# A change to a kernel

A Trainium2 kernel in Tile for eight cores. Each change is traced through the code before it is run; then its result is given, and at the end why.

## The inputs

From the reference program:

~~~python
D_MODEL = 1024
BATCH = 1
SEQ = 512
DEPTH = 2
CONV_CH = D_MODEL // 4
CONV_WIDTH = 31
MOBA_HEADS = 4
MOBA_HEAD_DIM = D_MODEL // 16
MOBA_WIDTH = MOBA_HEADS * MOBA_HEAD_DIM
MOBA_BLOCK = 256
MOBA_TOPK = 3
MOBA_Q_CHUNK = 64
GLA_HEADS = 4
GLA_WIDTH = D_MODEL // 2
GLA_DV = GLA_WIDTH // GLA_HEADS
GLA_DK = GLA_DV // 2
GLA_GATE_RANK = 16
GLA_TAU = 16.0
GLA_CHUNK = 32
MIX_WIDTH = CONV_CH + MOBA_WIDTH + GLA_WIDTH
D_FF = 2816
FFN_CONV_WIDTH = 3
NORM_EPS = 1e-6
NEG_INF = -1e30
COL_A = 2 * CONV_CH
COL_B = 3 * MOBA_WIDTH
COL_C_Q = GLA_HEADS * GLA_DK
COL_C_K = GLA_HEADS * GLA_DK
COL_C_V = GLA_WIDTH
COL_C_G = GLA_GATE_RANK
COL_C_R = GLA_WIDTH
COL_C = COL_C_Q + COL_C_K + COL_C_V + COL_C_G + COL_C_R
IN_COLS = COL_A + COL_B + COL_C
kernel_name = "hybrid_conformer_moba_gla_convffn"
_drawn_inputs = setup_float32
def setup_float32(seed: int = 0) -> dict:
    key = jax.random.key(0)
    ks = jax.random.split(key, 20)
    f32 = jnp.float32
    n = lambda k, shape, s: jax.random.normal(k, shape, f32) * s
    return {
        "x": n(ks[0], (BATCH, SEQ, D_MODEL), 1.0),
        "norm_mix_g": 1.0 + n(ks[1], (DEPTH, D_MODEL), 0.05),
        "w_in": n(ks[2], (DEPTH, D_MODEL, IN_COLS), D_MODEL ** -0.5),
        "conv_w": n(ks[3], (DEPTH, CONV_WIDTH, CONV_CH), CONV_WIDTH ** -0.5),
        "conv_b": n(ks[4], (DEPTH, CONV_CH), 0.02),
        "conv_ln_g": 1.0 + n(ks[5], (DEPTH, CONV_CH), 0.05),
        "conv_ln_b": n(ks[6], (DEPTH, CONV_CH), 0.02),
        "moba_out_g": 1.0 + n(ks[7], (DEPTH, MOBA_WIDTH), 0.05),
        "gla_gate_w": n(ks[8], (DEPTH, GLA_GATE_RANK, GLA_HEADS * GLA_DK), GLA_GATE_RANK ** -0.5),
        "gla_gate_b": n(ks[9], (DEPTH, GLA_HEADS * GLA_DK), 0.1),
        "gla_out_g": 1.0 + n(ks[10], (DEPTH, GLA_WIDTH), 0.05),
        "w_out": n(ks[11], (DEPTH, MIX_WIDTH, D_MODEL), MIX_WIDTH ** -0.5),
        "norm_ffn_g": 1.0 + n(ks[12], (DEPTH, D_MODEL), 0.05),
        "ffn_w_up": n(ks[13], (DEPTH, D_MODEL, 2 * D_FF), D_MODEL ** -0.5),
        "ffn_conv_w": n(ks[14], (DEPTH, FFN_CONV_WIDTH, 2 * D_FF), FFN_CONV_WIDTH ** -0.5),
        "ffn_conv_b": n(ks[15], (DEPTH, 2 * D_FF), 0.02),
        "ffn_w_down": n(ks[16], (DEPTH, D_FF, D_MODEL), D_FF ** -0.5),
        "final_g": 1.0 + n(ks[17], (D_MODEL,), 0.05),
    }
def setup_float32(seed=0):
    import zlib
    import numpy as np
    out = dict(_drawn_inputs(seed))
    spreads = {}
    factors = {'conv_b': 3.122, 'conv_ln_b': 5.706, 'ffn_conv_b': 2.952}
    for name, (base, spread) in spreads.items():
        noise = np.random.default_rng([zlib.crc32(name.encode()), seed]).standard_normal(out[name].shape)
        drawn = base * np.exp(spread * noise) if base else spread * noise
        out[name] = __import__('jax').numpy.asarray(drawn.astype(out[name].dtype))
    for name, factor in factors.items():
        out[name] = (out[name] * factor).astype(out[name].dtype)
    return out
def setup_inputs():
    return {k: jnp.asarray(v).astype(jnp.bfloat16) for k, v in setup_float32(0).items()}
~~~

## The kernel

This version passes the check below. Parts that the changes do not touch are left out, as marked.

~~~python
import ml_dtypes
import numpy as np
import concourse.bass as bass
from concourse import mybir
ALL = ("core_a", "core_b", "hbm")
PAIR = ("core_a", "core_b")
T = 256
EPS = 1e-6
LEAD = 1e4
def input_shard_spec():
    return {
        "norm_ffn_g": (None, ALL),
        "final_g": (ALL,),
        "conv_w": (None, None, ALL),
        "conv_b": (None, ALL),
        "conv_ln_g": (None, ALL),
        "conv_ln_b": (None, ALL),
        "gla_gate_w": (None, None, PAIR),
        "gla_gate_b": (None, PAIR),
        "w_out": (None, None, ALL),
        "ffn_w_down": (None, None, ALL),
    }
def _tables():
    p = np.arange(128)
    ident = np.eye(128)
    ones = np.ones((128, 128))
    cmask = np.where(p[None, :] <= p[:, None], 0.0, -1e30)
    gmask = ((p[:, None] // 32 == p[None, :] // 32) & (p[:, None] <= p[None, :])).astype(float)
    kmask = (p[:, None] // 32 == np.arange(4)[None, :]).astype(float)
    rep = (p[:, None] % 32 == np.arange(32)[None, :]).astype(float)
    return np.concatenate([ident, ones, cmask, gmask, kmask, rep], axis=1).astype(ml_dtypes.bfloat16)
def _ftables():
    t = np.arange(T)
    sm = np.broadcast_to((t % 32 != 0).astype(float), (128, T))
    es = np.where(np.arange(128) < 64, -1.0 / 16, 1.0 / 16)[:, None]
    mh = np.full((128, 4), -0.5)
    km = (np.arange(128)[:, None] // 32 == np.arange(4)[None, :]).astype(float)
    return np.concatenate([sm, es, mh, km], axis=1).astype(np.float32)
class VAP:
    def __init__(self, root, chain, rep):
        self.root, self.chain, self.rep = root, chain, rep
    def __getitem__(self, key):
        return VAP(self.root, self.chain + [("__getitem__", (key,), {})], self.rep[key])
    def _do(self, name, a, k):
        return VAP(self.root, self.chain + [(name, a, k)], getattr(self.rep, name)(*a, **k))
    def rearrange(self, *a, **k):
        return self._do("rearrange", a, k)
    def unsqueeze(self, *a):
        return self._do("unsqueeze", a, {})
    def to_broadcast(self, *a):
        return self._do("to_broadcast", a, {})
    def real(self):
        ap = self.root.view(self.root.bank)
        for name, a, k in self.chain:
            ap = getattr(ap, name)(*a, **k)
        return ap
class VT:
    def __init__(self, banks, shape, dtype, bf):
        self.banks, self.shape, self.dtype, self.bf = banks, shape, dtype, bf
        self.bank = None
        self.todo = 0
        self.ops = []
    def view(self, b):
        n = 1
        for s in self.shape[1:]:
            n *= s
        t = self.banks[b][:]
        if self.dtype == self.bf:
            t = t.bitcast(self.bf)
        t = t[0 : self.shape[0], 0:n]
        if len(self.shape) == 3:
            t = t.rearrange("p (a b) -> p a b", a=self.shape[1])
        return t
    def __getitem__(self, key):
        return VAP(self, [], self.view(0))[key]
class Op:
    def __init__(self, idx):
        self.idx = idx
        self.alts = []
        self.reads, self.writes = [], []
        self.preds, self.succs = set(), []
        self.vts = []
        self.table = None
        self.dma = 0.0
        self.lat = 0.0
        self.after = 0.0
        self.eng = None
        self.issued = 0.0
        self.prio = 0.0
        self.boost = 0.0
        self.lead = 0.0
        self.done = None
def _fsize(ap):
    n = 1
    for s in ap.shape[1:]:
        n *= s
    return n
class Rec:
    ENG = ("PE", "DVE", "ACT", "Pool", "SP")
    def __init__(self, nc, engines, mybir):
        self.nc, self.engines = nc, engines
        self.ops = []
        self.lead = 0.0
        self.acc = {}
        self.grp = None
        self.alt = None
        self.bf = mybir.dt.bfloat16
        self.f32 = mybir.dt.float32
        A = mybir.ActivationFunctionType
        self.tables = {A.Softplus: "sp", A.Exp: "et", A.Tanh: "et"}
    def rep(self, ap):
        return ap.rep if isinstance(ap, VAP) else ap
    def box(self, ap):
        r = self.rep(ap)
        key = ("v", id(ap.root)) if isinstance(ap, VAP) else r.tensor.name
        es = 4 if "32" in str(r.dtype) else 2
        (ps, pc), *rest = [list(x) for x in r.ap]
        p0, off = divmod(r.offset, ps)
        starts = [off]
        run = 1
        for s, c in sorted(([s, c] for s, c in rest if s), key=lambda v: v[0]):
            if s == run and len(starts) == 1:
                run *= c
            else:
                starts = [o + s * i for o in starts for i in range(c)]
        m = 0
        for o in starts:
            a, z = o * es // 4, -(-(o + run) * es // 4)
            m |= ((1 << (z - a)) - 1) << a
        return key, (p0, p0 + pc, m)
    def is_ap(self, x):
        return isinstance(x, VAP) or hasattr(x, "tensor")
    def cost(self, eng, m, a, k):
        out = k.get("out", a[0] if a else None)
        aps = [x for x in list(a) + list(k.values()) if self.is_ap(x)]
        n = _fsize(self.rep(out))
        psum = any(isinstance(x, VAP) for x in aps)
        wide = [self.rep(x) for x in aps if _fsize(self.rep(x)) > 4]
        n = max(_fsize(self.rep(x)) for x in aps)
        allbf = all(x.dtype == self.bf for x in wide)
        cols = sum(1 for q in ("scale", "bias", "scalar", "scalar1", "scalar2") if self.is_ap(k.get(q)))
        if eng == "PE":
            rhs = a[2] if m == "matmul" else a[1]
            return max(27.0, 0.513 * (_fsize(self.rep(rhs)) if m == "matmul" else 128))
        if eng == "ACT":
            return (51 if isinstance(k["in_"], VAP) else 94) + 0.833 * n + 93 * (cols + ("accum_out" in k))
        if eng == "DVE":
            if m == "memset":
                return 15 + 0.3 * n
            base = 65.0 + 61 * cols + (65 if "accum_out" in k else 0)
            if m in ("tensor_copy", "tensor_scalar"):
                return base + ((0.52 if allbf else 1.04) if psum else (0.27 if allbf else 0.53)) * n
            if m == "tensor_tensor":
                return base + (0.53 if allbf and not psum else 1.04) * n
            if m == "tensor_tensor_scan":
                return base + 2.02 * n
            return base + 1.04 * n
        if eng == "Pool":
            if m == "memset":
                return 30.0
            if n <= 4:
                return 346 + 159 * n
            return 60 + 2.21 * n + 170 * cols
        return 50.0
    def call(self, eng, m, a, k):
        if self.alt is not None:
            self.alt.append((eng, m, a, k))
            return
        if self.grp is not None:
            self.grp.append((eng, m, a, k))
            return
        return self.add([(eng, [(m, a, k)])])
    def add(self, alts, reads=None, writes=None):
        op = Op(len(self.ops))
        op.lead = self.lead
        for eng, calls in alts:
            op.alts.append((eng, calls, sum(self.cost(eng, m, a, k) for m, a, k in calls)))
        for m, a, k in [x for _, calls in alts for x in calls]:
            if m == "ag":
                op.writes.append(a[0])
                op.reads.append(a[1])
                continue
            for i, x in enumerate(a):
                if self.is_ap(x):
                    (op.writes if i == 0 else op.reads).append(x)
            for n, x in k.items():
                if self.is_ap(x):
                    (op.writes if n in ("out", "accum_out") else op.reads).append(x)
            if alts[0][0] == "ACT" and m == "activation" and k["func"] in self.tables:
                op.table = self.tables[k["func"]]
        for lst, wr in ((op.reads, False), (op.writes, True)):
            for ap in lst:
                r = self.rep(ap)
                if "DRAM" in str(r.space) and not isinstance(ap, VAP):
                    continue
                key, b = self.box(ap)
                hist = self.acc.setdefault(key, [])
                keep = []
                for o, w, hb in hist:
                    ov = b[0] < hb[1] and hb[0] < b[1] and (b[2] & hb[2]) != 0
                    if ov and (w or wr) and o is not op:
                        op.preds.add(o)
                    covered = wr and o is not op and b[0] <= hb[0] and hb[1] <= b[1] and (hb[2] & ~b[2]) == 0
                    if not covered:
                        keep.append((o, w, hb))
                keep.append((op, wr, b))
                self.acc[key] = keep
                if isinstance(ap, VAP) and ap.root not in op.vts:
                    op.vts.append(ap.root)
        for v in op.vts:
            v.ops.append(op)
        self.ops.append(op)
        return op
    def pre(self, dst, done):
        op = Op(len(self.ops))
        op.done = done
        key, b = self.box(dst)
        self.acc.setdefault(key, []).append((op, True, b))
        op.alts = [("SP", [], 0.0)]
        self.ops.append(op)
    def group(self):
        return _Group(self)
    def flex(self, *fns):
        self.alt = []
        for f in fns:
            f()
        alts, self.alt = self.alt, None
        return self.add([(e, [(m, a, k)]) for e, m, a, k in alts])
    def vt(self, shape, dtype):
        return VT(self.banks, shape, dtype, self.bf)
    LAT = {"PE": 197.0, "DVE": 140.0, "ACT": 160.0, "Pool": 80.0, "SP": 60.0}
    KEEP = 0.6
    BIAS = {"DVE": 200.0, "ACT": 0.0, "Pool": 0.0}
    SELF = {"PE": 0.0, "DVE": 127.0, "ACT": 140.0, "Pool": 100.0, "SP": 0.0}
    def schedule(self):
        ops = self.ops
        for o in ops:
            for p in o.preds:
                p.succs.append(o)
            for v in o.vts:
                v.todo += 1
        for o in reversed(ops):
            d = min(x[2] for x in o.alts)
            best = o.lead
            for s in o.succs:
                best = max(best, s.prio)
            o.prio = d + o.lat + o.dma + 100.0 + best
        npred = {o: len(o.preds) for o in ops}
        fin, feng = {}, {}
        free = dict(self.free)
        cur_table = None
        dma_free = self.dma_free
        hw = []
        bank_free = [0.0] * 8
        bank_eng = [None] * 8
        bank_used = [False] * 8
        ready = {e: [] for e in self.ENG}
        rdy = {}
        def push(o):
            for e, _, _ in o.alts:
                ready[e].append(o)
        def data_ready(o, e):
            t = o.after
            for p in o.preds:
                if p.eng == e == "Pool" and o.dma:
                    t = max(t, p.issued)
                elif p.lat or p.dma:
                    t = max(t, fin[p])
                else:
                    t = max(t, fin[p] + (self.SELF[e] if feng[p] == e else self.LAT[feng[p]]))
            return t
        def bank_for(e, n):
            c = sorted((bank_free[b] + (self.SELF[e] if bank_eng[b] == e else self.LAT.get(bank_eng[b], 0.0)), b) for b in range(7) if not bank_used[b])
            return c[:n] if len(c) >= n else None
        left = len(ops)
        seq = []
        for o in ops:
            if o.done is not None:
                fin[o], feng[o] = o.done, "SP"
                o.lat = 1.0
                left -= 1
                for s in o.succs:
                    npred[s] -= 1
        for o in ops:
            if not npred[o] and o.done is None:
                push(o)
        while left:
            best = None
            for e in self.ENG:
                cand = []
                for o in ready[e]:
                    t = max(free[e], data_ready(o, e))
                    need = [v for v in o.vts if v.bank is None]
                    if need:
                        bk = bank_for(e, len(need))
                        if bk is None:
                            continue
                        t = max(t, bk[-1][0])
                    dur = next(d for x, _, d in o.alts if x == e)
                    if e == "ACT" and o.table and o.table != cur_table:
                        t = max(t, free[e] + 1290.0)
                    if e == "SP":
                        if len(hw) >= 8:
                            t = max(t, hw[-8])
                    cand.append((t, dur, o))
                if not cand:
                    continue
                tmin = min(c[0] for c in cand)
                t, dur, o = max((c for c in cand if c[0] <= tmin + 40.0), key=lambda c: (c[2].prio + c[2].boost, -c[2].idx))
                if len(o.alts) > 1:
                    end = t + dur + self.BIAS[e]
                    other = min(max(free[x], data_ready(o, x)) + d + self.BIAS[x] for x, _, d in o.alts if x != e)
                    if other < end:
                        rest = [c for c in cand if c[2] is not o]
                        if not rest:
                            best = min(best, (t + 1e-3, e, o, dur), key=lambda b: b[0]) if best else (t + 1e-3, e, o, dur)
                            continue
                        tmin = min(c[0] for c in rest)
                        t, dur, o = max((c for c in rest if c[0] <= tmin + 40.0), key=lambda c: (c[2].prio + c[2].boost, -c[2].idx))
                if best is None or t < best[0]:
                    best = (t, e, o, dur)
            assert best is not None, "schedule stuck"
            t, e, o, dur = best
            for v in o.vts:
                if v.bank is None:
                    v.bank = bank_for(e, 1)[0][1]
                    bank_used[v.bank] = True
            end = t + dur
            free[e] = end
            if e == "ACT" and o.table:
                cur_table = o.table
            done = end
            o.issued = end
            if o.dma or o.lat:
                s = max(end, dma_free)
                dma_free = s + o.dma
                done = s + o.dma + o.lat
                if e == "SP":
                    hw.append(done)
            fin[o], feng[o] = done, e
            o.start, o.eng, o.end = t, e, done
            for v in o.vts:
                v.todo -= 1
                if not v.todo:
                    bank_used[v.bank] = False
                    bank_free[v.bank], bank_eng[v.bank] = done, e
            for x, _, _ in o.alts:
                ready[x].remove(o)
            for s in o.succs:
                npred[s] -= 1
                if not npred[s]:
                    push(s)
            seq.append(o)
            left -= 1
        self.length = max(fin.values())
        pe = sorted((o for o in seq if o.eng == "PE"), key=lambda o: o.start)
        last = self.free["PE"]
        for o in pe + [None]:
            gap = (o.start if o else last) - last
            for i in range(int(gap * self.KEEP / 131.0)):
                f = Op(-1)
                f.alts, f.eng, f.start = [("PE", [self.idle], 131.0)], "PE", last + 131.0 * i
                seq.append(f)
            if o:
                last = o.start + o.alts[0][2]
        self.order = sorted(seq, key=lambda o: (o.start, o.idx))
    def emit(self, ag):
        def res(x):
            return x.real() if isinstance(x, VAP) else x
        for o in self.order:
            calls = next(c for e, c, _ in o.alts if e == o.eng)
            for m, a, k in calls:
                a = [res(x) for x in a]
                k = {n: res(x) for n, x in k.items()}
                if m == "ag":
                    ag(*a)
                else:
                    getattr(self.engines[o.eng], m)(*a, **k)
class _Group:
    def __init__(self, rec):
        self.rec = rec
    def __enter__(self):
        self.rec.grp = []
    def __exit__(self, *exc):
        calls, self.rec.grp = self.rec.grp, None
        if exc[0] is None:
            self.rec.add([(calls[0][0], [(m, a, k) for _, m, a, k in calls])])
class Eng:
    def __init__(self, rec, name):
        self._r, self._n = rec, name
    def __getattr__(self, m):
        return lambda *a, **k: self._r.call(self._n, m, a, k)
def kernel(tc, ins, outs):
    nc = tc.nc
    bf = mybir.dt.bfloat16
    f32 = mybir.dt.float32
    i32 = mybir.dt.int32
    A = mybir.ActivationFunctionType
    ALU = mybir.AluOpType
    AX = mybir.AxisListType
    out = outs[0]
    JW = (128, 128, 96)
    R = Rec(nc, {"PE": nc.tensor, "DVE": nc.vector, "ACT": nc.scalar, "Pool": nc.gpsimd, "SP": nc.sync}, mybir)
    V, S, P, PE, SP = (Eng(R, n) for n in ("DVE", "ACT", "Pool", "PE", "SP"))
    import contextlib
    stack = contextlib.ExitStack()
    with stack:
        cp = stack.enter_context(tc.sbuf_pool(name="const", bufs=1))
        ps = stack.enter_context(tc.psum_pool(name="ps", bufs=1))
        R.banks = [ps.tile([128, 512], f32, name=f"bank{i}") for i in range(7)]
        idle = ps.tile([128, 512], f32, name="idle")
        stack.enter_context(tc.manual_schedule())
        rings = {}
        def wk(shape, dt, name, c, bufs=1):
            key = (name, c)
            if key not in rings:
                rings[key] = [[cp.tile(shape, dt, name=f"{name}_{c}_{i}") for i in range(bufs)], 0]
            ring = rings[key]
            ring[1] += 1
            return ring[0][(ring[1] - 1) % bufs]
        def copy(out, in_):
            R.flex(lambda: V.tensor_copy(out=out, in_=in_), lambda: S.copy(out=out, in_=in_))
        tabd = nc.inline_tensor(_tables())
        ftabd = nc.inline_tensor(_ftables())
        NT = 128 * 4 + 4 + 32
        tab = cp.tile([128, NT], bf, name="tab")
        ftab = cp.tile([128, T + 9], f32, name="ftab")
        ident = tab[:, 0:128]
        ones = tab[:, 128:256]
        cmask = tab[:, 256:384]
        gmask = tab[:, 384:512]
        kmask = ftab[:, T + 5 : T + 9]
        rep = tab[:, 516:548]
        smask = ftab[:, 0:T]
        escale = ftab[:, T : T + 1]
        mh = cp.tile([128, 4], f32, name="mh")
        nc.vector.memset(mh[:], -0.5)
        mhalf = mh[:]
        def load(dst, src, dma, after=0.0, q="SP"):
            o = R.call(q, "dma_start", (), dict(out=dst, in_=src))
            if q == "Pool":
                o.alts = [(e, c, 500.0) for e, c, _ in o.alts]
            else:
                o.alts = [(e, c, 450.0) for e, c, _ in o.alts]
            o.dma, o.lat, o.after = dma, 1500.0, after
            o.boost = 1e7 - 1e3 * o.idx
            return o
        def gated(dst, corner, src, dma, after):
            g = R.call("Pool", "memset", (corner, 0.0), {})
            g.after = after
            g.boost = 1e6
            load(dst, src, dma)
        stga = cp.tile([128, 128], bf, name="stga")
        warm = cp.tile([128, 512], bf, name="warm")
        stg = cp.tile([128, 128], bf, name="stg")
        nc.vector.memset(warm[:], 0.0)
        nc.vector.memset(stga[:], 0.0)
        nc.vector.memset(stg[:], 0.0)
        xf = ins["x"][0].rearrange("(b p) c -> p b c", p=128)
        xtok = cp.tile([128, 4, 1024], bf, name="xtok")
        wsrc = [ins["w_in"][l].rearrange("(k p) c -> p k c", p=128) for l in range(2)]
        wgt = [cp.tile([128, 8, 16], bf, name=f"g16_{l}") for l in range(2)]
        gw = [cp.tile([16, 64], bf, name=f"gw_{l}") for l in range(2)]
        def early(eng, dst, src, done):
            eng.dma_start(out=dst, in_=src)
            R.pre(dst, done)
        early(nc.scalar, xtok[:, 0, :], xf[:, 0, :], 2900.0)
        early(nc.sync, tab[:], tabd[:], 3400.0)
        early(nc.scalar, xtok[:, 1, :], xf[:, 1, :], 3900.0)
        early(nc.sync, wgt[0][:], wsrc[0][:, :, 2304:2320], 4400.0)
        early(nc.sync, gw[0][:], ins["gla_gate_w"][0], 4450.0)
        early(nc.sync, stga[0:8, :], ins["norm_mix_g"][0].rearrange("(k c) -> k c", k=8), 4500.0)
        early(nc.sync, stga[8:10, 0:64], ins["gla_gate_b"][:, :], 4550.0)
        pid = nc.sync.partition_id()
        R.free = {"PE": 300.0, "DVE": 700.0, "ACT": 950.0, "Pool": 400.0, "SP": 3200.0}
        R.dma_free = 3300.0
        R.idle = ("matmul", (idle[:, 0:256], warm[:, 0:128], warm[:, 0:256]), dict(start=True, stop=True))
        hd = pid // 2
        pa = pid % 2
        wi = [cp.tile([128, 8, 704], bf, name=f"wi_{l}") for l in range(2)]
        wo = [cp.tile([128, 8, 128], bf, name=f"wo_{l}") for l in range(2)]
        wu = [cp.tile([128, 8, 704], bf, name=f"wu_{l}") for l in range(2)]
        wd = [cp.tile([128, 8, 3, 128], bf, name=f"wd_{l}") for l in range(2)]
        SEG = [
            (0, 64, hd * 64 + 1280, 730),
            (64, 64, hd * 64 + 1536, 730),
            (384, 32, pid * 32, 450),
            (416, 32, pid * 32 + 256, 450),
            (448, 64, pid * 64 + 1792, 730),
            (512, 64, pid * 64 + 1792 + 64 - pa * 128, 730),
            (640, 64, pid * 64 + 2320, 730),
            (256, 64, hd * 64 + 512, 730),
            (320, 64, hd * 64 + 768, 730),
            (576, 32, pid * 32 + 1024, 450),
            (608, 32, pid * 32 + 1024 + 32 - pa * 64, 450),
        ]
        def seg(l, i, after=None):
            d, n, off, dma = SEG[i]
            dst, src = wi[l][:, :, d : d + n], wsrc[l][:, :, bass.ds(off, n)]
            if after is None:
                load(dst, src, dma)
            else:
                gated(dst, wi[l][0:1, 0, d : d + 1], src, dma, after)
        def wo_parts(l):
            src = ins["w_out"][l]
            yield wo[l][0:64], wo[l][0:1, 0, 0:1], src[512:1024].rearrange("(r p) c -> p r c", p=64), 740
            yield wo[l][64:96], wo[l][64:65, 0, 0:1], src[256:512].rearrange("(r p) c -> p r c", p=32), 370
            yield wo[l][96:128], wo[l][96:97, 0, 0:1], src[0:256].rearrange("(r p) c -> p r c", p=32), 370
        def wu_parts(l):
            src = ins["ffn_w_up"][l].rearrange("(k p) c -> p k c", p=128)
            for k in range(0, 8, 2):
                for gv in range(2):
                    yield (
                        wu[l][:, k : k + 2, 352 * gv : 352 * gv + 352],
                        wu[l][0:1, k, 352 * gv : 352 * gv + 1],
                        src[:, k : k + 2, bass.ds(pid * 352 + 2816 * gv, 352)],
                        540,
                    )
        def wd_parts(l):
            src = ins["ffn_w_down"][l].rearrange("(r q) c -> q r c", q=352)
            for j in range(3):
                for r in range(0, 8, 4):
                    yield (
                        wd[l][0 : JW[j], r : r + 4, j, :],
                        wd[l][0:1, r, j, 0:1],
                        src[128 * j : 128 * j + JW[j], r : r + 4],
                        660,
                    )
        R_FFN, R_FIN, R_LG, R_LB, R_WS, R_CW, R_FT, R_FB, R_MIX = 0, 2, 3, 5, 7, 23, 39, 75, 87
        stgf = cp.tile([128, 128], bf, name="stgf")
        nc.vector.memset(stgf[:], 0.0)
        xt = cp.tile([128, 4, 128], bf, name="xt")
        cbr = cp.tile([1, 64], bf, name="cbr")
        for i in range(2):
            seg(0, i)
        load(ftab[:], ftabd[:], 400)
        for i in range(2, 6):
            seg(0, i)
        load(xtok[:, 2, :], xf[:, 2, :], 730)
        load(xtok[:, 3, :], xf[:, 3, :], 730)
        for i in range(6, 11):
# ... lines 542 to 562 left out
        for d, _, s, dm in wo_parts(0):
            load(d, s, dm)
        for d, _, s, dm in wu_parts(0):
# ... lines 566 to 576 left out
        cola = cp.tile([128, 8], f32, name="cola")
        gbn = cp.tile([128, 2], f32, name="gbn")
# ... lines 579 to 583 left out
        cols = cp.tile([128, 128], f32, name="cols")
        colb = cp.tile([128, 16], f32, name="colb")
        lnh = cp.tile([32, 4], f32, name="lnh")
        cvw = [cp.tile([128, 8, 32], bf, name=f"lm_{l}") for l in range(2)]
# ... lines 588 to 603 left out
        def prep_conv(l):
            for m0, m1, r in ((0, 1, R_CW + l), (1, 8, R_CW + 2 + 7 * l)):
                n = m1 - m0
                V.scalar_tensor_tensor(
                    out=cvw[l][:, m0:m1, :],
                    in0=cols[:, r : r + n].unsqueeze(2).to_broadcast([128, n, 32]),
                    scalar=0.5,
                    in1=rep.unsqueeze(1).to_broadcast([128, n, 32]),
                    op0=ALU.mult,
                    op1=ALU.mult,
                )
        def scale_wo(l):
            for r in range(8):
                col = colb[:, 8 * l + r : 8 * l + r + 1]
                R.flex(
                    lambda: S.activation(out=wo[l][:, r, :], in_=wo[l][:, r, :], func=A.Copy, scale=col),
                    lambda: V.tensor_scalar(out=wo[l][:, r, :], in0=wo[l][:, r, :], scalar1=col, scalar2=None, op0=ALU.mult),
                    lambda: P.tensor_scalar(out=wo[l][:, r, :], in0=wo[l][:, r, :], scalar1=col, scalar2=None, op0=ALU.mult),
                )
        def prep_z(l):
# ... lines 624 to 637 left out
        xag = {(n, c): cp.tile([128, 8, T], bf, name=f"xag{n}_{c}") for n in range(2) for c in range(2)}
        yag = {c: cp.tile([128, 8, T], bf, name=f"yag{c}") for c in range(2)}
        qag = {(n, c): cp.tile([128, 8, 2], f32, name=f"qag{n}_{c}") for n in range(2) for c in range(2)}
        sag = {c: cp.tile([128, 8, 4], f32, name=f"sag{c}") for c in range(2)}
        gag = {(c, j): cp.tile([128, 8, T], bf, name=f"gag{c}_{j}") for c in range(2) for j in range(3)}
        def allgather(dst, src, dma):
            o = R.call("Pool", "ag", (dst, src), {})
            o.alts = [(e, c, 40.0) for e, c, _ in o.alts]
            o.dma, o.lat = dma, 700.0 if dma > 100 else 900.0
            return o
        xr = {c: [cp.tile([128, T], f32, name=f"xr{c}_{i}") for i in range(2)] for c in range(2)}
        xcur = {0: 0, 1: 0}
        def rsqrt(out, x, n):
            P.tensor_tensor(out=out, in0=x, in1=mhalf[:, 0:n], op=ALU.pow)
# ... lines 652 to 665 left out
        def rstd_of_x(n, c, dt):
            ms = wk([128, 2], f32, "ms", c)
            V.tensor_reduce(out=ms[:], in_=qag[n % 2, c][:].rearrange("p r b -> p b r"), axis=AX.X, op=ALU.add)
            rs = wk([128, 2], dt, "rs" if dt == bf else "rsf", c)
            rsqrt(rs[:], ms[:], 2)
            return rs
        def bcast(rows, src, n, c, name):
            bc = R.vt([rows, n * 128], f32)
            with R.group():
                for b in range(n):
                    PE.matmul(bc[:, b * 128 : (b + 1) * 128], src[:, b : b + 1].to_broadcast([128, rows]), ident, start=True, stop=True)
            return bc
        def normed(n, c, h, off):
            rs = rstd_of_x(n, c, bf)
            bc = bcast(128, rs, 2, c, "bc")
            bcs = wk([128, T], bf, "bcs", c)
            S.copy(out=bcs[:], in_=bc[:])
            for k in range(0, 8, 2):
                V.tensor_tensor(
                    out=h[:, k : k + 2, off : off + T],
                    in0=xag[n % 2, c][:, k : k + 2, 0:T],
                    in1=bcs[:].unsqueeze(1).to_broadcast([128, 2, T]),
                    op=ALU.mult,
                )
        def first_norm(c, h):
            for b in range(2):
# ... lines 692 to 695 left out
                R.flex(
                    lambda: S.activation(out=junk, in_=xb, func=A.Square, accum_out=ss[:]),
                    lambda: V.scalar_tensor_tensor(out=junk, in0=xb, scalar=1.0, in1=xb, op0=ALU.mult, op1=ALU.mult, accum_out=ss[:]),
                )
                V.tensor_scalar(out=ss[:], in0=ss[:], scalar1=1.0 / 1024, scalar2=EPS, op0=ALU.mult, op1=ALU.add)
# ... lines 701 to 715 left out
        def residual(c):
            px = R.vt([128, 1024], bf)
            with R.group():
                for b in range(2):
                    PE.transpose(px[:, b * 128 : (b + 1) * 128], xt[:, 2 * c + b, :], ident)
            copy(xr[c][0][:], px[:, 0:T])
        lay = {}
        vtb = cp.tile([128, 4, 192], bf, name="vt")
        kTb = cp.tile([64, 512], bf, name="kT")
        Ib = cp.tile([128, 32 + 512 + 4], bf, name="I")
        V.memset(Ib[:, 0:36], 0.0)
        def mix(l, c):
# ... lines 728 to 730 left out
            L = lay.setdefault(l, {})
# ... lines 732 to 739 left out
            def proj(c0, n):
                p = R.vt([n, T], f32)
                for k0 in range(0, 8, 2):
                    with R.group():
                        for k in range(k0, k0 + 2):
                            PE.matmul(p[:], w[:, k, c0 : c0 + n], h[:, k, :], start=(k == 0), stop=(k == 7))
                return p
# ... lines 747 to 751 left out
            E = wk([128, T], f32, "E", c)
# ... lines 753 to 763 left out
            kg = wk([64, T], bf, "kg", c)
            R.flex(lambda: V.tensor_copy(out=kg[:], in_=qk[64:128, :]), lambda: S.copy(out=kg[:], in_=qk[64:128, :]))
            rst = wk([128, 2, 64], bf, "rst", c)
            for b in range(2):
# ... lines 768 to 778 left out
            R.flex(
                lambda: S.activation(out=qT[:], in_=pm[0:64, :], func=A.Copy, scale=0.125),
                lambda: V.tensor_scalar(out=qT[:], in0=pm[0:64, :], scalar1=0.125, scalar2=None, op0=ALU.mult),
            )
            copy(kT[:, t0 : t0 + T], pm[64:128, :])
            yb = wk([128, 2, 32], f32, "yb", c)
            spay = wk([128, 4], f32, "spay", c)
            for b in range(2):
# ... lines 787 to 794 left out
                R.flex(
                    lambda: S.activation(out=yj[:], in_=pc[:], func=A.Square, accum_out=spay[:, 2 + b : 3 + b]),
                    lambda: V.scalar_tensor_tensor(out=yj[:], in0=yb[:, b, :], scalar=1.0, in1=yb[:, b, :], op0=ALU.mult, op1=ALU.mult, accum_out=spay[:, 2 + b : 3 + b]),
                )
            allgather(sag[c][:], spay[:], 50.0)
# ... lines 800 to 806 left out
            for i in range(4):
                R.flex(
                    lambda: V.tensor_scalar(out=kgm[:, :, i, :], in0=pk[:, :, 64:128], scalar1=kmask[:, i : i + 1], scalar2=None, op0=ALU.mult),
                    lambda: S.activation(out=kgm[:, :, i, :], in_=pk[:, :, 64:128], func=A.Copy, scale=kmask[:, i : i + 1]),
                )
            pat = R.vt([128, 2, 128], f32)
# ... lines 813 to 819 left out
            for b in range(2):
# ... lines 821 to 828 left out
                for i in range(4):
                    t = b * 128 + i * 32
                    U = wk([64, 128], f32, "U", 0, 4)
# ... lines 832 to 850 left out
            for b in range(2):
# ... lines 852 to 857 left out
                nm = wk([128, 1], f32, f"nm{b}", c)
                V.tensor_reduce(out=nm[:], in_=sc[:, 0 : nk * 128], axis=AX.X, op=ALU.max, negate=True)
                pr_ = wk([128, 512], bf, f"prob{b}", c)
                S.activation(out=pr_[:, 0 : nk * 128], in_=sc[:, 0 : nk * 128], func=A.Exp, bias=nm[:], accum_out=lsum[:, b : b + 1])
# ... lines 862 to 877 left out
            for b in range(2):
                R.flex(
                    lambda: V.tensor_scalar(out=yt[:, b, 64:96], in0=o2[:, b, 0:32], scalar1=mrs[:, b : b + 1], scalar2=None, op0=ALU.mult),
                    lambda: S.activation(out=yt[:, b, 64:96], in_=o2[:, b, 0:32], func=A.Copy, scale=mrs[:, b : b + 1]),
                )
            pyt = R.vt([96, 1024], bf)
# ... lines 884 to 894 left out
            V.scalar_tensor_tensor(out=var[:], in0=cs4[:, 2:4], scalar=1.0 / 256, in1=m2[:], op0=ALU.mult, op1=ALU.subtract)
            V.tensor_scalar(out=var[:], in0=var[:], scalar1=0.0, scalar2=1e-5, op0=ALU.max, op1=ALU.add)
            crs = wk([128, 2], f32, "crs", c)
            rsqrt(crs[:], var[:], 2)
# ... lines 899 to 909 left out
            R.flex(
                lambda: V.tensor_scalar(out=t2[:], in0=pcT[:, 0:T], scalar1=lng, scalar2=lnb, op0=ALU.mult, op1=ALU.add),
                lambda: S.activation(out=t2[:], in_=pcT[:, 0:T], func=A.Identity, scale=lng, bias=lnb),
            )
            V.scalar_tensor_tensor(out=ypay[96:128, :], in0=t3[:], scalar=1.0, in1=t2[:], op0=ALU.add, op1=ALU.mult)
# ... lines 915 to 924 left out
        def ffn(l, c):
# ... lines 926 to 934 left out
            for j in range(3):
# ... lines 936 to 955 left out
                R.flex(
                    lambda: V.tensor_tensor(out=gm[0:w], in0=conv[0][0:w], in1=conv[1][0:w], op=ALU.mult),
                    lambda: P.tensor_tensor(out=gm[0:w], in0=conv[0][0:w], in1=conv[1][0:w], op=ALU.mult),
                )
                g = wk([128, T], bf, "g", c, 2)
# ... lines 961 to 1003 left out
        R.schedule()
        nsem = sum(1 for o in R.ops if o.done is None and o.alts[0][1][0][0] == "ag")
        cc = stack.enter_context(
            tc.collective(
# ... lines 1008 to 1013 left out
        def send(dst, src):
            s = sems.pop(0)
            inc = cc.remote_dma_broadcast_einops(dst, src, remote_sem=s, repeat="R p f -> S p R f")
            cc.wait_inc(s, inc, acquire=[dst])
        R.emit(send)
~~~

## The check

Each version is built for the chip and then run in the instruction-level simulator with its race detector on. The run must end, and the outputs must be finite and agree with the reference within bounds. A version can fail by a data race, a semaphore race, a deadlock, NaN or inf, wrong values, a read of memory that it has not written, or a refusal by the build. The simulator fills memory that was never written with NaN and refuses most reads of bytes that still belong to an earlier tile. Tile gives a tile its slot at its first write; tiles of one tag take their slots in the order in which the code first writes them, while other ready work may be reordered; a deadlock over slots is found when the kernel is built.

## Change 1, to the kernel above

~~~diff
--- before.py
+++ after.py
@@ -7,6 +7,7 @@
 T = 256
 EPS = 1e-6
 LEAD = 1e4
+WAIT = 40.0
 def input_shard_spec():
     return {
         "norm_ffn_g": (None, ALL),
@@ -298,7 +299,9 @@
                         t = max(t, bk[-1][0])
                     dur = next(d for x, _, d in o.alts if x == e)
                     if e == "ACT" and o.table and o.table != cur_table:
-                        t = max(t, free[e] + 1290.0)
+                        s = max(free[e], t - 1290.0)
+                        dur += max(t, free[e] + 1290.0) - s
+                        t = s
                     if e == "SP":
                         if len(hw) >= 8:
                             t = max(t, hw[-8])
@@ -306,7 +309,7 @@
                 if not cand:
                     continue
                 tmin = min(c[0] for c in cand)
-                t, dur, o = max((c for c in cand if c[0] <= tmin + 40.0), key=lambda c: (c[2].prio + c[2].boost, -c[2].idx))
+                t, dur, o = max((c for c in cand if c[0] <= tmin + WAIT), key=lambda c: (c[2].prio + c[2].boost, -c[2].idx))
                 if len(o.alts) > 1:
                     end = t + dur + self.BIAS[e]
                     other = min(max(free[x], data_ready(o, x)) + d + self.BIAS[x] for x, _, d in o.alts if x != e)
@@ -316,7 +319,7 @@
                             best = min(best, (t + 1e-3, e, o, dur), key=lambda b: b[0]) if best else (t + 1e-3, e, o, dur)
                             continue
                         tmin = min(c[0] for c in rest)
-                        t, dur, o = max((c for c in rest if c[0] <= tmin + 40.0), key=lambda c: (c[2].prio + c[2].boost, -c[2].idx))
+                        t, dur, o = max((c for c in rest if c[0] <= tmin + WAIT), key=lambda c: (c[2].prio + c[2].boost, -c[2].idx))
                 if best is None or t < best[0]:
                     best = (t, e, o, dur)
             assert best is not None, "schedule stuck"
~~~

### Trace

1. Hunks in order.
   - Hunk 1 adds the module constant `WAIT = 40.0`; it touches no buffer.
   - Hunk 2 alters the candidate time of an ACT op whose `o.table` differs from `cur_table`: start, duration, and through them `o.start`, `free["ACT"]` and `fin`.
   - Hunks 3 and 4 replace the literal `40.0` by `WAIT` in two candidate windows.
   - No tile, shape, tag or semaphore call is edited. Bank choice and emission order can move, since both come from `schedule`.

2. `WAIT`. It is defined at module level, and `schedule` reads it as a global. No printed line rebinds it, and 40.0 equals the old literal. Hunks 1, 3 and 4 are neutral.

3. Arithmetic of hunk 2. Before it, `t` is `max(free[e], data_ready(o, e))`, raised by the bank time when a bank is needed. Then `s = max(free[e], t - 1290.0)` and `dur += max(t, free[e] + 1290.0) - s`.
   - With free 5000 and t 5000: s = 5000, dur grows by 1290, end = 6290 + d. The old end was also 6290 + d.
   - With free 5000 and t 5800: s = 5000, end = 6290 + d, as before.
   - With free 5000 and t 9000: s = 7710, dur grows by 1290, end = 9000 + d, as before.

   The modelled end is unchanged. Only the start moves, and ACT ops do not overlap because s >= free.

4. Does anything else use the start? `o.start, o.eng, o.end = t, e, done` stores s. `self.order = sorted(seq, key=lambda o: (o.start, o.idx))` orders emission by it, and `emit` walks that order, so program order is start order. Under the old code a consumer's start was at least `data_ready`, hence after each producer's start, and the sort kept producers first. The new start can precede `data_ready` by up to 1290.

5. Is a consumer then emitted before its producer? That needs s < producer start. Take the gate chain: a Softplus (table "sp") ends at free = f, a DVE scan uses its result, and an Exp (table "et") uses the scan. The lines joining them are left out, so this is an instance of the model's cost. The scan starts at f + SELF/LAT = f + 160, lasts 65 + 2.02 * 256 = 582, and ends at f + 742. The Exp is data-ready at f + 882. With no ACT op between, s = max(f, f + 882 - 1290) = f. The Exp sorts at f, ahead of the scan at f + 160.

6. A printed instance: `V.tensor_reduce(out=nm[:], ...)` followed by `S.activation(... func=A.Exp, bias=nm[:], ...)`. With nk = 1 the reduce costs 65 + 133 = 198 and the DVE latency is 140, so the Exp is ready 338 after the reduce starts. If "sp" was last loaded, as by the other chunk's Softplus, and ACT was free before the reduce started, s lies before that start. The Exp is then emitted before the writer of `nm`.

7. Could busy ACT hide every case? A non-table ACT op running past the producer's start would make s later than that start. But the new candidate time is s itself, so a ready table op with s = free becomes the earliest candidate and is chosen over ops ready later. `cur_table` starts as None, and Softplus and Exp/Tanh alternate over two layers and two chunks, so several switches are met. After gathers, with a modelled 700 to 900 latency, ACT has little else to do. At least one inversion is very likely, though the exact timeline cannot be formed from the printed lines.

8. Does any wait restore the order? `emit` calls the engine method directly; `preds` are not passed to Tile. Tile derives dependencies from accesses in program order. A reader emitted first gets no edge to the later writer, and the writer instead becomes a write after that read. No race or cycle follows, which removes B and D as the natural outcome. The reader sees older bytes.

9. Which bytes? The `wk` tiles come from `cp.tile`, one per name and chunk, written only by their producers. In layer 0 they have no earlier writer, so an inverted read meets never-written SBUF. In layer 1 it meets layer-0 values, which are finite but wrong. An inverted PSUM read can meet an unused bank or an earlier VT's values.

10. PSUM ownership for a reader that is not inverted: `bank_used` is released at the last user in seq order with `done` unchanged, and a later VT starts after `bank_free`. An early-started table op that itself opens a bank could begin before that bank's previous user, but table ops read VTs already opened. This closes.

11. Weighing. The start-based sort turned an early table load into an early instruction, and nothing rebuilds the order. The first switches fall in layer 0, where the inverted operand's tile is fresh, so a read of unwritten memory is forecast first. NaN and stale finite values are the runners-up. A pass needs ACT busy at every producer's start.

Verdict before the run: it reads memory that it has not written, or goes out of bounds (chance of passing: 14 in 100).

### Result

The version read memory that it had not written, or went out of bounds.

~~~text
concourse.bass_interp.WorkerFailure: Worker process crashed during simulation: 1 (exit code 1), 3 (exit code 1), 4 (exit code 1), 5 (exit code 1), 6 (exit code 1), 7 (exit code 1), 8 (exit code 1)
Worker 1 raised RuntimeError: Attempt to read data for sbuf tensor cs_0_0_188 (id: 68) accessed memory that's uninitialized
(The other workers' errors are in this exception's `raised`, and on stderr.)
~~~

## Trying a fix

Steps 4, 5 and 9 found it: `cs_0_0_188`, a ring tile of chunk 0, is read before its writer is emitted. Emission must sort by the instruction's start, not the table load's. `bank_free` needs the same care: an early-committed table reader can finish after the last-committed user.

~~~diff
--- before.py
+++ after.py
@@ -342,10 +342,11 @@
                     hw.append(done)
             fin[o], feng[o] = done, e
-            o.start, o.eng, o.end = t, e, done
+            o.start, o.eng, o.end = end - next(d for x, _, d in o.alts if x == e), e, done
             for v in o.vts:
                 v.todo -= 1
                 if not v.todo:
                     bank_used[v.bank] = False
-                    bank_free[v.bank], bank_eng[v.bank] = done, e
+                    tail = max(v.ops, key=lambda x: x.end)
+                    bank_free[v.bank], bank_eng[v.bank] = tail.end, tail.eng
             for x, _, _ in o.alts:
                 ready[x].remove(o)
~~~

The end minus the instruction's own cost is `max(t, free[e] + 1290.0)` for a table switch, never before `data_ready`, so writers sort before readers. A bank's next opener starts after every old user. The early selection and its charged load remain. No tile or count grows. The reordered engines could still expose a gather whose reuse across cores rested on timing, or move values; both seem less likely than a pass. Chance of passing: 83 in 100.

The patched version passed the check.

The run, made with both hunks, bears out that recording the instruction's own start cures the fault; the patched version was not run on a chip. The early choice and the charged table load stay. That `cs_0_0_188` is a ring tile and is read ahead of its writer rests partly on left-out lines. The `bank_free` hunk had no run of its own, so its need is not proven; in exchange it may make a bank count as free later.

## Why change 1 failed

The rule comes from the code: `emit` walks `sorted(seq, key=lambda o: (o.start, o.idx))` and passes no `preds`, so the recorded start alone sets program order. Before the change it was never before `data_ready`, table load included, which kept writers ahead of readers. On a chip (not run) the reader would also precede its writer, and the result would be wrong.

The trace in hindsight. The forecast was right. Step 4 decided it, and step 5 gave an order that fits the message; 65 + 2.02 * 256 = 582, f + 742 and f + 882 recount correctly.

Step 9 is false in "one per name and chunk": `wk` keeps a ring of `bufs` tiles, 4 for `U` and 2 for `g`. Its "In layer 0 they have no earlier writer" fails there too: `g` is taken three times over two tiles.

Step 7's "is chosen over ops ready later" holds only beyond `WAIT`; within 40 the higher priority wins.

Step 10's "This closes" is too quick. `bank_free` takes the end of the user committed last, which need not be the latest end. In the failing version such a reader was still sorted at its early start. With the instruction's own start recorded, a bank's next opener could sort ahead of it, and the second hunk excludes that. No run shows that it happened.

Step 11's "A pass needs ACT busy at every producer's start" is too wide. Of the producers, only those of table-switching ACT ops matter, and one that starts 1290 or more before its reader's `data_ready` is never overtaken.

Steps 5, 7 and 10 rested on left-out lines for the Softplus chain, the table switches and the table ops' operands. The runs bear out that an inversion occurs. The `nm` case of step 6 was not shown by the message; the patched version lacks it, since its starts respect `data_ready`.

To carry over. When a list scheduler emits by sorted start time, check that any edit to the recorded start still sorts each op after the ops that it depends on, earlier users of a reused bank included, even when the modelled end is unchanged. A start at or after the time when the operands and the bank are ready is enough for that, though not required.
